# A change to a kernel

A Trainium2 kernel in Tile. Each change is traced through the code before it is run; then its result is given, and at the end why.

## The inputs

From the reference program:

~~~python
D_MODEL = 2048
BATCH = 1
SEQ = 256
DEPTH = 2
A_HEADS = 8
A_HEAD_DIM = 128
A_ROT_DIM = A_HEAD_DIM // 4
IDX_HEADS = 16
IDX_DIM = 64
IDX_ROT_DIM = IDX_DIM // 4
TOPK_MAX = 256
MLA_HEADS = 8
MLA_NOPE = 128
MLA_ROPE = 64
MLA_V = 128
Q_LORA = 512
KV_LORA = 256
FFN_DIM = -(-8 * D_MODEL // (3 * 256)) * 256
ROPE_THETA = 500000.0
MLA_ROPE_THETA = 10000.0
ALPHA = (2 * DEPTH) ** 0.25
BETA = (8 * DEPTH) ** -0.25
LN_EPS = 1e-5
RMS_EPS = 1e-6
Q_BLOCK = 128
SPARSE_Q_BLOCK = 64
A_WIDTH = A_HEADS * A_HEAD_DIM
IN_SIZES = (A_WIDTH, A_WIDTH, A_WIDTH, IDX_HEADS * IDX_DIM, IDX_HEADS, IDX_DIM, Q_LORA, KV_LORA, MLA_ROPE)
IN_COLS = sum(IN_SIZES)
kernel_name = "hybrid_dsa_mla_deepnorm_block"
_drawn_inputs = setup_inputs
def setup_inputs(seed: int = 0) -> dict:
    key = jax.random.key(seed)
    ks = jax.random.split(key, 16)
    f32 = jnp.float32
    nrm = lambda k, shape, scale: jax.random.normal(k, shape, f32) * scale
    mix_width = A_WIDTH + MLA_HEADS * MLA_V
    return {
        "x": jax.random.normal(ks[0], (BATCH, SEQ, D_MODEL), f32),
        "positions": jnp.broadcast_to(jnp.arange(SEQ, dtype=jnp.int32), (BATCH, SEQ)),
        "w_in": nrm(ks[1], (DEPTH, D_MODEL, IN_COLS), D_MODEL ** -0.5),
        "g_cq": 1.0 + nrm(ks[2], (DEPTH, Q_LORA), 0.02),
        "g_ckv": 1.0 + nrm(ks[3], (DEPTH, KV_LORA), 0.02),
        "w_uq": nrm(ks[4], (DEPTH, Q_LORA, MLA_HEADS * (MLA_NOPE + MLA_ROPE)), Q_LORA ** -0.5),
        "w_ukv": nrm(ks[5], (DEPTH, KV_LORA, MLA_HEADS * (MLA_NOPE + MLA_V)), KV_LORA ** -0.5),
        "w_o": nrm(ks[6], (DEPTH, mix_width, D_MODEL), BETA * mix_width ** -0.5),
        "ln1_g": 1.0 + nrm(ks[7], (DEPTH, D_MODEL), 0.02),
        "ln1_b": nrm(ks[8], (DEPTH, D_MODEL), 0.02),
        "w_gate": nrm(ks[9], (DEPTH, D_MODEL, FFN_DIM), D_MODEL ** -0.5),
        "w_up": nrm(ks[10], (DEPTH, D_MODEL, FFN_DIM), D_MODEL ** -0.5),
        "w_down": nrm(ks[11], (DEPTH, FFN_DIM, D_MODEL), BETA * FFN_DIM ** -0.5),
        "ln2_g": 1.0 + nrm(ks[12], (DEPTH, D_MODEL), 0.02),
        "ln2_b": nrm(ks[13], (DEPTH, D_MODEL), 0.02),
    }
def setup_inputs(seed=0):
    import zlib
    import numpy as np
    out = dict(_drawn_inputs(seed))
    spreads = {}
    factors = {'g_cq': 8.0, 'g_ckv': 8.0}
    for name, (base, spread) in spreads.items():
        noise = np.random.default_rng([zlib.crc32(name.encode()), seed]).standard_normal(out[name].shape)
        drawn = base * np.exp(spread * noise) if base else spread * noise
        out[name] = __import__('jax').numpy.asarray(drawn.astype(out[name].dtype))
    for name, factor in factors.items():
        out[name] = (out[name] * factor).astype(out[name].dtype)
    return out
~~~

## The kernel

This version passes the check below. Parts that the changes do not touch are left out, as marked.

~~~python
import math
from contextlib import ExitStack
import numpy as np
import concourse.bass as bass
import concourse.tile as tile
from concourse import mybir
from concourse._compat import with_exitstack
from concourse.masks import make_identity
F32 = mybir.dt.float32
F32R = mybir.dt.float32r
I32 = mybir.dt.int32
AF = mybir.ActivationFunctionType
ALU = mybir.AluOpType
AX = mybir.AxisListType
PSUM = bass.MemoryType.PSUM
P = 128
D = 2048
S = 256
NT = S // P
DEPTH = 2
A_HEADS, A_DIM, A_ROT = 8, 128, 32
I_HEADS, I_DIM, I_ROT = 16, 64, 16
M_HEADS, M_NOPE, M_ROPE, M_V = 8, 128, 64, 128
QL, KVL = 512, 256
FFN = 5632
TOPK = min(256, S // 4)
THETA, M_THETA = 500000.0, 10000.0
ALPHA = (2 * DEPTH) ** 0.25
LN_EPS, RMS_EPS = 1e-5, 1e-6
A_SCALE = A_DIM ** -0.5
M_SCALE = (M_NOPE + M_ROPE) ** -0.5
IW_SCALE = I_HEADS ** -0.5 * I_DIM ** -0.5
BIG = 1e38
MASKED = -3.0e38
TAKEN = -3.4e38
KU = 2
C = 512
NKT = D // P
NFC = FFN // C
RAW = 4
UNITS, MORE = 5, 2
RAWMORE, RAWSUM = 3, 2
HALF = NKT // KU // 2
SOONER = 60
SOON = 200
FIRSTD = 3
T2, T2MORE = 4, 7
QI0, TA, QI1, TB, KA0, QA0, VA0, KA1, QA1, VA1 = range(10)
IN_BLOCKS = [(3072, 512), (4096, 512), (3584, 512), (4608, 400), (1024, 512), (0, 512),
             (2048, 512), (1536, 512), (512, 512), (2560, 512)]
def _freqs():
    def f(theta, rot):
        half = rot // 2
        e = np.float32(-2.0) * np.arange(half, dtype=np.float32) / np.float32(rot)
        return [float(v) for v in np.float32(theta) ** e]
    return f(THETA, A_ROT) + f(M_THETA, M_ROPE)
@with_exitstack
def hybrid_trunk(ctx: ExitStack, tc: tile.TileContext, x, xt_in, pos, w_in, g_cq, g_ckv, w_uq,
                 w_ukv, w_o, ln1_g, ln1_b, ln1_T, w_gu, w_down, ln2_g, ln2_b, ln2_T, out):
    nc = tc.nc
    const = ctx.enter_context(tc.tile_pool(name="const", bufs=1))
    sb = ctx.enter_context(tc.tile_pool(name="sb", bufs=1))
    ps = ctx.enter_context(tc.tile_pool(name="ps", bufs=1, space=PSUM))
    uid = [0]
    def nm(s):
        uid[0] += 1
        return f"{s}{uid[0]}"
    def t8(shape, dt, s):
        return sb.tile(shape, dt, name=nm(s), tag="a8", bufs=10)
    phase = {"name": None, "pool": None, "cm": None, "n": 0}
    def turn(name):
        if phase["cm"] is not None:
            phase["cm"].__exit__(None, None, None)
        phase["cm"] = None
        if name is not None:
            phase["cm"] = tc.tile_pool(name=nm(name), bufs=1)
            phase["pool"] = phase["cm"].__enter__()
        phase["name"] = name
    def pt(shape, dt, s, tag=None, bufs=1):
        assert phase["name"] == "att"
        return phase["pool"].tile(shape, dt, name=nm(s), tag=tag or s, bufs=bufs)
    def t4(shape, dt, s):
        return pt(shape, dt, s, "a4", 8)
    def t2(shape, s, dt=F32):
        if phase["name"] == "att":
            phase["t2"] = phase.get("t2", 0) + 1
            if phase["t2"] * T2MORE % (T2 + T2MORE) < T2MORE:
                return pt(shape, dt, s, "t2", T2MORE)
        return sb.tile(shape, dt, name=nm(s), tag="t2", bufs=T2)
    def small(shape, s, bufs=4):
        return sb.tile(shape, F32, name=nm(s), tag=s, bufs=bufs)
    turns = {}
    def bank(i, s):
        return ps.tile([P, C], F32, name=nm(s), tag=f"b{i}", bufs=1)
    def in_turn(s, first, n):
        turns[s] = turns.get(s, -1) + 1
        return bank(first + turns[s] % n, s)
    def acc():
        return in_turn("acc", 0, 4)
    def trp():
        return in_turn("tr", 4, 2)
    def att():
        return ps.tile([P, 2, C], F32, name=nm("att"), tag="b67", bufs=1)
    mm = nc.tensor.matmul
    def f(ap):
        return ap.bitcast(F32)
    xt = [t8([P, D], F32, "x") for _ in range(NT)]
    xh = [t8([P, NKT, P], F32R, "xh") for _ in range(NT)]
    xl = [t8([P, NKT, P], F32R, "xl") for _ in range(NT)]
    def load_xT(u):
        ks = slice(KU * u, KU * u + KU)
        s = t2([P, NT, KU, P], "xs")
        nc.sync.dma_start(s, xt_in[u])
        for t in range(NT):
            split(xh[t][:, ks, :], xl[t][:, ks, :], s[:, t])
    def load_x():
        for t in range(NT):
            nc.sync.dma_start(xt[t], x[t * P:(t + 1) * P, :])
    ident = const.tile([P, P], F32, name="ident")
    masks = {}
    mhalf = const.tile([P, 1], F32, name="mhalf")
    make_identity(nc, ident)
    def make_masks():
        cmask, selmask = (pt([P, S], F32, s) for s in ("cmask", "selmask"))
        masks.update(c=cmask, sel=selmask)
        nc.gpsimd.memset(cmask, 0.0)
        nc.gpsimd.affine_select(out=cmask[:, P:], in_=cmask[:, P:], compare_op=ALU.is_ge, fill=MASKED,
                                base=0, pattern=[[-1, P]], channel_multiplier=1)
        nc.vector.tensor_scalar(selmask, cmask, 1.0 / 3.0, -BIG, ALU.mult, ALU.add)
    def causal(m, t):
        return m if t else m[:, P:]
    freqs = _freqs()
    NF = len(freqs)
    cosA = const.tile([P, NT, 16], F32, name="cosA")
    cosM = const.tile([P, NT, 32], F32, name="cosM")
    sinA = const.tile([P, NT, 2, 16], F32, name="sinA")
    sinM = const.tile([P, NT, 2, 32], F32, name="sinM")
    def rope_tables():
        work = t2([P, 9, NF], "rope")
        invf = work[:, 8, :]
        for i, v in enumerate(freqs):
            nc.gpsimd.memset(invf[:, i:i + 1], v)
        pos_i = const.tile([P, NT], I32, name="pos_i")
        with nc.allow_non_contiguous_dma(reason="one position per partition"):
            nc.gpsimd.dma_start(pos_i, pos.rearrange("o (t p) -> p (o t)", p=P))
        pos_f = const.tile([P, NT], F32, name="pos_f")
        nc.vector.tensor_copy(pos_f, pos_i)
        a, ab = work[:, 0:2, :], work[:, 6:8, :]
        for t in range(NT):
            nc.vector.tensor_scalar(a[:, t, :], invf, pos_f[:, t:t + 1], None, ALU.mult)
        af = a.rearrange("p t f -> p (t f)")
        k, kh = (work[:, i:i + 2, :].rearrange("p t f -> p (t f)") for i in (2, 4))
# ... lines 153 to 161 left out
        def rounded(dst, src, scale):
            nc.vector.tensor_scalar(dst, src, scale, magic, ALU.mult, ALU.add)
            nc.vector.tensor_scalar(dst, dst, magic, None, ALU.subtract)
        def take(m):
            for c in parts:
                nc.vector.scalar_tensor_tensor(af, m, -c, af, op0=ALU.mult, op1=ALU.add)
        rounded(k, af, 1.0 / two_pi)
        rounded(kh, k, 2.0 ** -11)
        nc.vector.tensor_scalar(kh, kh, 2.0 ** 11, None, ALU.mult)
        nc.vector.tensor_tensor(k, k, kh, op=ALU.subtract)
        for c in parts:
            for m in (kh, k):
                nc.vector.scalar_tensor_tensor(af, m, -c, af, op0=ALU.mult, op1=ALU.add)
        rounded(k, af, 1.0 / two_pi)
        take(k)
        pi = float(np.nextafter(np.float32(math.pi), np.float32(0)))
        nc.vector.tensor_scalar(af, af, pi, -pi, ALU.min, ALU.max)
        hp = const.tile([P, 1], F32, name="hp")
        nc.vector.memset(hp, math.pi / 2)
        nc.vector.scalar_tensor_tensor(ab.rearrange("p t f -> p (t f)"), af, -1.0, af, op0=ALU.mult, op1=ALU.max)
        for c, s, lo, hi in ((cosA, sinA, 0, 16), (cosM, sinM, 16, 48)):
            nc.scalar.activation(c, ab[:, :, lo:hi], AF.Sin, bias=hp, scale=-1.0)
            nc.scalar.activation(s[:, :, 1, :], a[:, :, lo:hi], AF.Sin)
            nc.vector.tensor_scalar(s[:, :, 0, :], s[:, :, 1, :], -1.0, None, ALU.mult)
    def rope(dst, src, nh, hd, rot, cos, sin):
        half = rot // 2
        s3 = src.rearrange("p (h d) -> p h d", d=hd)
        d3 = dst.rearrange("p (h d) -> p h d", d=hd)
        a = t2([P, nh, 2, half], "ra")
# ... lines 191 to 199 left out
    def step(task):
        try:
            task[0] = units_gone[0] + (next(task[1]) or 1)
        except StopIteration:
            tasks.remove(task)
    def tick():
        units_gone[0] += 1
        for task in list(tasks):
            if task in tasks and task[0] <= units_gone[0]:
                step(task)
    def spawn(gen):
        task = [0, gen]
        tasks.append(task)
        step(task)
        return task
    def behind(*before):
        while any(b in tasks for b in before):
            yield 1
    def finish(*ends):
        while any(e in tasks for e in ends):
            for task in list(tasks):
                if any(e in tasks for e in ends):
                    step(task)
    def some(key, have, more):
        if phase["name"] == "more":
            phase[key] = phase.get(key, 0) + 1
            if phase[key] * more % (have + more) < more:
                return phase["pool"], more
        return sb, have
    def load_raw(src, n):
        pool, bufs = some("raw", RAW, RAWMORE)
        raw = pool.tile([P, KU * C], F32, name=nm("raw"), tag="raw", bufs=bufs)
        nc.sync.dma_start(raw[:, :n], src)
        return raw
    def load_sum(a, b):
        raw = phase["pool"].tile([P, KU * C], F32, name=nm("sum"), tag="sum", bufs=RAWSUM)
        nc.sync.dma_start(raw, a)
        nc.gpsimd.dma_start(raw, b, accum_op=ALU.add)
        return raw
    def parts(raw, n, own=None):
        if own is not None:
            wh, wl = own[:, 0], own[:, 1]
        else:
            pool, bufs = some("n", UNITS, MORE)
            wh = pool.tile([P, KU * C], F32R, name=nm("wh"), tag="wh", bufs=bufs)
            wl = pool.tile([P, KU * C], F32R, name=nm("wl"), tag="wl", bufs=bufs)
        nc.scalar.activation(wh[:, :n], raw[:, :n], AF.Copy)
        nc.vector.tensor_tensor(wl[:, :n], raw[:, :n], f(wh[:, :n]), op=ALU.subtract)
        return wh[:, :n].rearrange("p (k c) -> p k c", k=KU), wl[:, :n].rearrange("p (k c) -> p k c", k=KU)
    def load_unit(src, n):
        return parts(load_raw(src, n), n)
    def proj(units, lhs, n, before=None, split_t=None, banks=None):
        o = [bank(i, "acc") for i in banks] if banks else [acc() for _ in range(NT)]
        loaded = []
        last = len(units) - 1
        def go(t, u):
            (wh, wl), ks = loaded[u], units[u][1]
            for j, k in enumerate(ks):
                h, l = lhs(t, k)
                a, b = wh[:, j, :n], wl[:, j, :n]
                first, final = u == 0 and j == 0, u == last and j == len(ks) - 1
                mm(o[t][:, :n], h, a, start=first, stop=False)
                mm(o[t][:, :n], h, b, start=False, stop=False)
                mm(o[t][:, :n], l, a, start=False, stop=final)
        for u, (src, ks) in enumerate(units):
            if before is not None:
                before(u)
            loaded.append(load_unit(src, src.shape[-1]))
            for t in range(1 if split_t else NT):
                go(t, u)
            tick()
        if split_t:
            split_t()
            for u in range(len(units)):
                go(1, u)
                tick()
        return o
    def transpose4(srcs, psum):
        for i, s in enumerate(srcs):
            nc.tensor.transpose(psum[:, i * P:(i + 1) * P], s, ident)
    def split(hi, lo, src):
        nc.scalar.activation(hi, src, AF.Copy)
        nc.vector.tensor_tensor(lo, src, f(hi), op=ALU.subtract)
    def xlhs(xh, xl):
        return lambda t, k: (xh[t][:, k, :], xl[t][:, k, :])
    def moments(y):
        st = small([P, D // C, 6], "bnst")
        for c in range(D // C):
            nc.vector.bn_stats(st[:, c, :], y[:, c * C:(c + 1) * C])
        mv = small([P, 2], "bnmv")
        nc.vector.bn_aggr(mv, st.rearrange("p c s -> p (c s)"))
        rs = small([P, 1], "bnrs")
        ve = small([P, 1], "bnve")
        nc.vector.tensor_scalar(ve, mv[:, 1:2], LN_EPS, None, ALU.add)
        nc.gpsimd.tensor_tensor(rs, ve, mhalf, op=ALU.pow)
        return mv[:, 0:1], rs
    def normalise(y, m):
        mu, rs = m
        for c in range(D // C):
            sl = slice(c * C, (c + 1) * C)
            nc.vector.tensor_scalar(y[:, sl], y[:, sl], mu, rs, ALU.subtract, ALU.mult)
            yield c, sl
    def norm_T(gbT, y, hi, lo, wait):
        for _ in normalise(y, moments(y)):
            pass
        yield wait
        pair = att()
        for c in range(D // C):
# ... lines 308 to 317 left out
    def load_gbT(src):
        gbT = sb.tile([P, 2, NKT], F32, name=nm("gbT"), tag="gbT", bufs=2)
        nc.gpsimd.dma_start(gbT, src)
        return gbT
    def load_gb(g, b, sl):
        gc, bc = t2([P, C], "g"), t2([P, C], "b")
        nc.gpsimd.dma_start(gc, g[sl].partition_broadcast(P))
        nc.gpsimd.dma_start(bc, b[sl].partition_broadcast(P))
        return gc, bc
    def affine(g, b, c, by=None):
        sl = slice(c * C, (c + 1) * C)
        gc, bc = load_gb(g, b, sl)
        for v in (gc, bc) if by else ():
            nc.scalar.activation(v, v, AF.Copy, scale=by)
        for t in range(NT):
            nc.vector.tensor_tensor(xt[t][:, sl], xt[t][:, sl], gc, op=ALU.mult)
            nc.vector.tensor_tensor(xt[t][:, sl], xt[t][:, sl], bc, op=ALU.add)
    def gains():
        g, b, b2 = (t8([P, D], F32, s) for s in ("gall", "ball", "ball"))
        for d, v in ((g, ln2_g), (b, ln2_b), (b2, ln2_b)):
            nc.gpsimd.dma_start(d, v[DEPTH - 1].partition_broadcast(P))
        return g, b, b2
# ... lines 340 to 344 left out
        def store(v, c0, n, queue=nc.sync):
            queue.dma_start(out[t * P:(t + 1) * P, c0:c0 + n], v)
# ... lines 347 to 370 left out
    def softmax_head(lg, t, n):
        mx = small([P, 1], "mx")
        nc.vector.tensor_reduce(mx, lg, axis=AX.X, op=ALU.max, negate=True)
        sm = small([P, 1], "sm")
        nc.scalar.activation(lg, lg, AF.Exp, bias=mx, accum_out=sm)
        rc = small([P, 1], "rc")
        nc.vector.reciprocal(rc, sm)
        nc.vector.tensor_scalar(lg, lg, rc, None, ALU.mult)
    def attend(logits_of, scale, bias, v_of, oh, ol, h0):
        lgs = []
        lp = att()
        logits_of(h0, [[lp[:, j, 0:P], lp[:, j, P:3 * P]] for j in range(2)])
        for t in range(NT):
            n = P * (t + 1)
            lg = t2([P, 2, n], "lg")
            nc.vector.scalar_tensor_tensor(lg, lp[:, :, t * P:t * P + n], scale,
                                           bias[t].unsqueeze(1).to_broadcast([P, 2, n]), op0=ALU.mult, op1=ALU.add)
            for j in range(2):
                softmax_head(lg[:, j, :], t, n)
            lgs.append(lg)
        yield 3
        prs = []
        for j in range(2):
            tp = trp()
            transpose4([lgs[0][:, j, :], lgs[1][:, j, 0:P], lgs[1][:, j, P:]], tp)
            pr = t2([P, 3 * P], "pr")
            nc.scalar.activation(pr, tp[:, :3 * P], AF.Copy)
            prs.append(pr)
        yield 1
        op = trp()
        for j, pr in enumerate(prs):
            v0, v1 = v_of(h0 + j)
            ov = op[:, j * S:(j + 1) * S]
            mm(ov, v0, pr[:, 0:S], start=True, stop=False)
            mm(ov[:, P:], v1, pr[:, S:], start=False, stop=True)
        split(oh.rearrange("p j t -> p (j t)"), ol.rearrange("p j t -> p (j t)"), op)
    def layer(l, xh, xl, norms, last):
        xk = xlhs(xh, xl)
        def in_chunk(b, before=None, split_t=None):
            n = IN_BLOCKS[b][1]
            return proj([(w_in[b][l, u], range(u * KU, (u + 1) * KU)) for u in range(NKT // KU)], xk, n,
                        before, split_t)
        def transpose_out(s, dst):
            tp = trp()
            transpose4([s[:, j * P:(j + 1) * P] for j in range(4)], tp)
            nc.scalar.activation(dst, tp.rearrange("p (k t) -> p k t", k=4), AF.Copy)
# ... lines 417 to 429 left out
        def dup_rope(src, cos, sin, rot):
            s = t2([P, 2, 64], "dup")
            nc.scalar.activation(s[:, 0, :], src, AF.Copy)
            rope(s[:, 0, :], src, 1, 64, rot, cos, sin)
            nc.vector.tensor_copy(s[:, 1, :], s[:, 0, :])
            return s
        def dup_T(s, tp):
            transpose4([s.rearrange("p a b -> p (a b)")], tp)
        def dup_out(dst, t, tp):
            nc.scalar.activation(dst[:, t * P:(t + 1) * P], tp[:, :P], AF.Copy)
# ... lines 440 to 450 left out
        def rms(src, n, g):
            y = t2([P, n], "rn")
            ss = small([P, 1], "ss")
            nc.scalar.activation(y, src, AF.Square, accum_out=ss)
            ve = small([P, 1], "rve")
            nc.gpsimd.tensor_scalar(ve, ss, 1.0 / n, RMS_EPS, ALU.mult, ALU.add)
            rs = small([P, 1], "rrs")
            nc.gpsimd.tensor_tensor(rs, ve, mhalf, op=ALU.pow)
            nc.vector.scalar_tensor_tensor(y, src, rs, g, op0=ALU.mult, op1=ALU.mult)
            return y
        def rms_T(y, n, tp):
            transpose4([y[:, i * P:(i + 1) * P] for i in range(n // P)], tp)
        def rms_out(n, dst, t, tp):
            tv = tp[:, :n].rearrange("p (k t) -> p k t", t=P)
            with tc.high_priority(offset=SOON):
                split(dst[:, 0, :, t * P:(t + 1) * P], dst[:, 1, :, t * P:(t + 1) * P], tv)
        def tb_post(o):
            gq = t2([P, QL], "gq")
            gk = t2([P, KVL], "gk")
            nc.gpsimd.dma_start(gq, g_cq[l].partition_broadcast(P))
            nc.gpsimd.dma_start(gk, g_ckv[l].partition_broadcast(P))
            ckv = t2([P, NT, KVL], "ckv")
            sd = []
            for t in range(NT):
                nc.scalar.activation(cq[t][:, 432:512], o[t][:, 0:80], AF.Copy)
                nc.scalar.activation(ckv[:, t, :], o[t][:, 80:336], AF.Copy)
                sd.append(dup_rope(o[t][:, 336:400], cosM[:, t], sinM[:, t], M_ROPE))
            ys = [(rms(ckv[:, t, :], KVL, gk), rms(cq[t], QL, gq)) for t in range(NT)]
            yield 3
            for t, (yk, yq) in enumerate(ys):
                if t:
                    yield 2
                tp, tq = trp(), trp()
                rms_T(yk, KVL, tp[:, P:])
                dup_T(sd[t], tp)
                rms_T(yq, QL, tq)
                rms_out(KVL, ckvT, t, tp[:, P:])
                dup_out(kpT, t, tp)
                rms_out(QL, cqT, t, tq)
        def indexer():
            yield from behind(p_ta, p_qi0, p_qi1)
            score = [pt([P, P * (t + 1)], F32, f"score{t}") for t in range(NT)]
            for t in range(NT):
                n = P * (t + 1)
                per = C // n
                for h0 in range(0, I_HEADS, 2 * per):
# ... lines 497 to 508 left out
                    for j in range(per):
                        for r in range(2):
                            h = h0 + 2 * j + r
                            nc.vector.scalar_tensor_tensor(
                                score[t], rl[r][:, j, :], wi[t][:, h:h + 1],
                                causal(masks["c"], t) if h == 0 else score[t], op0=ALU.mult, op1=ALU.add)
                    yield 2
            for t in range(NT):
                for _ in range(TOPK // 8):
                    m8 = small([P, 8], "m8")
                    nc.vector.max(m8, score[t])
                    nc.vector.match_replace(score[t], m8, score[t], TAKEN)
                    yield 1
                nc.vector.tensor_scalar(bias[t], score[t], (MASKED + TAKEN) / 2, BIG, ALU.is_le, ALU.mult)
                nc.vector.tensor_tensor(bias[t], bias[t], causal(masks["sel"], t), op=ALU.add)
        def cqk(t, k):
            return cqT[:, 0, k, t * P:(t + 1) * P], cqT[:, 1, k, t * P:(t + 1) * P]
        def ckk(t, k):
            return ckvT[:, 0, k, t * P:(t + 1) * P], ckvT[:, 1, k, t * P:(t + 1) * P]
        def nope_T(dst, blocks, nk, rhs):
            us = [load_unit(b, KU * C) for b in blocks]
            for hp in range(2):
                o = acc()
                for j in range(2):
                    h = 2 * hp + j
                    ov = o[:, j * S:(j + 1) * S]
                    for k in range(nk):
                        wh, wl = (m[:, k % KU, h * P:(h + 1) * P] for m in us[k // KU])
                        mm(ov, wh, rhs[:, 0, k, :], start=k == 0, stop=False)
                        mm(ov, wh, rhs[:, 1, k, :], start=False, stop=False)
                        mm(ov, wl, rhs[:, 0, k, :], start=False, stop=k == nk - 1)
                nc.scalar.activation(dst[:, 2 * hp:2 * hp + 2, :].rearrange("p j t -> p (j t)"), o, AF.Copy)
                if hp or nk > KU:
                    tick()
        oT = {}
        def mla_half(hf):
            qn = t4([P, 4, S], F32, "qn")
            kn = t4([P, 4, S], F32, "kn")
            vb = t4([P, NT, C], F32, "vb")
            nope_T(qn, [w_uq[hf][l, u] for u in range(2)], QL // P, cqT)
            nope_T(kn, [w_ukv[hf][l, 0]], KVL // P, ckvT)
            o = proj([(w_ukv[2 + hf][l, 0], range(2))], ckk, C)
            for t in range(NT):
                nc.scalar.activation(vb[:, t, :], o[t], AF.Copy)
            return qn, kn, vb
        def mla_attend(hp, m, wait, *before):
            yield wait
            yield from behind(*before)
            qn, kn, vb = m
            if "B" not in oT:
                oT["B"] = [t8([P, M_HEADS, S], F32R, "oB") for _ in range(2)]
            def logits(h0, dst):
                ts = [slice(t * P, (t + 1) * P) for t in range(NT)]
                for j in range(2):
                    for t in range(NT):
                        h = (h0 + j) % 4
                        mm(dst[j][t], qn[:, h, ts[t]], kn[:, h, :P * (t + 1)], start=t == 0, stop=False)
                for t in range(NT):
                    for j in range(2):
                        pr = slice(64 * j, 64 * j + 64)
                        mm(dst[j][t], qpT[pr, h0 // 2, ts[t]], kpT[pr, :P * (t + 1)], start=False, stop=t == NT - 1)
            h0 = 2 * hp
            yield from attend(logits, M_SCALE, [causal(masks["c"], t) for t in range(NT)],
                              lambda h: (vb[:, 0, (h % 4) * P:(h % 4 + 1) * P], vb[:, 1, (h % 4) * P:(h % 4 + 1) * P]),
                              oT["B"][0][:, h0:h0 + 2, :], oT["B"][1][:, h0:h0 + 2, :], h0)
        def dsa_qk(b):
            dst = t4([P, 4, S], F32, "qk")
            o = in_chunk(b)
            return dst, spawn(heads_T(o, 4, A_DIM, A_ROT, [cosA[:, t] for t in range(NT)],
                                      [sinA[:, t] for t in range(NT)], dst))
        def dsa_v(b):
            va = t4([P, NT, C], F32, "va")
            o = in_chunk(b)
            for t in range(NT):
                nc.scalar.activation(va[:, t, :], o[t], AF.Copy)
            return va
        def dsa_attend(hp, kaT, qaT, va, wait, *before):
            yield wait
            yield from behind(*before)
            if "A" not in oT:
                oT["A"] = [t8([P, A_HEADS, S], F32R, "oA") for _ in range(2)]
            def logits(h0, dst):
                for j in range(2):
                    for t in range(NT):
                        h = (h0 + j) % 4
                        mm(dst[j][t], qaT[:, h, t * P:(t + 1) * P], kaT[:, h, :P * (t + 1)], start=t == 0,
                           stop=t == NT - 1)
            h0 = 2 * hp
            yield from attend(logits, A_SCALE, bias,
                              lambda h: (va[:, 0, (h % 4) * P:(h % 4 + 1) * P], va[:, 1, (h % 4) * P:(h % 4 + 1) * P]),
                              oT["A"][0][:, h0:h0 + 2, :], oT["A"][1][:, h0:h0 + 2, :], h0)
        def aff(c):
            if l:
                affine(ln2_g[l - 1], ln2_b[l - 1], c)
        qi_whole = t8([P, I_HEADS // 2, S], F32, "qiT")
        qiT = [qi_whole[:, 0:4, :], qi_whole[:, 4:8, :]]
        if l == 0:
            turn("att")
            o = in_chunk(QI0, load_xT)
            nc.gpsimd.memset(mhalf, -0.5)
            make_masks()
            rope_tables()
        else:
            o = in_chunk(QI0, None, lambda: finish(*norms))
            turn("att")
            make_masks()
        p_qi0 = spawn(heads_T(o, 8, I_DIM, I_ROT, cosI, sinI, qiT[0]))
        kiT, kpT = pt([P, S], F32, "kiT"), pt([P, S], F32, "kpT")
        wi = [pt([P, I_HEADS], F32, "wi", bufs=2) for _ in range(NT)]
        cq = [pt([P, QL], F32, "cq", bufs=2) for _ in range(NT)]
        cqT = t8([P, 2, QL // P, S], F32R, "cqT")
        ckvT = t4([P, 2, KVL // P, S], F32R, "ckvT")
        qpT = t4([P, M_HEADS // 2, S], F32, "qpT")
        bias = [pt([P, P * (t + 1)], F32, f"selb{t}") for t in range(NT)]
        o = in_chunk(TA)
        p_ta = spawn(ta_post(o))
        o = in_chunk(QI1)
        p_qi1 = spawn(heads_T(o, 8, I_DIM, I_ROT, cosI, sinI, qiT[1]))
        p_ix = spawn(indexer())
        o = in_chunk(TB)
        p_tb = spawn(tb_post(o))
        if l == 0:
            load_x()
        ka, p_ka = dsa_qk(KA0)
        finish(p_tb)
        o = proj([(w_uq[2][l, u], range(u * KU, (u + 1) * KU)) for u in range(QL // P // KU)], cqk, C)
        p_qp = spawn(heads_T(o, M_HEADS, M_ROPE, M_ROPE, [cosM[:, t] for t in range(NT)],
                             [sinM[:, t] for t in range(NT)], qpT))
        m = mla_half(0)
        b = [spawn(mla_attend(0, m, 1, p_qp)), spawn(mla_attend(1, m, 4, p_qp))]
        qa, p_qa = dsa_qk(QA0)
        va = dsa_v(VA0)
        finish(*b)
        a = [spawn(dsa_attend(i, ka, qa, va, 1 + 3 * i, p_ix, p_ka, p_qa)) for i in range(2)]
        m = mla_half(1)
        ka, p_ka = dsa_qk(KA1)
        b = [spawn(mla_attend(2 + i, m, 1 + 3 * i)) for i in range(2)]
        aff(0)
        aff(1)
# ... lines 648 to 650 left out
        va = dsa_v(VA1)
        finish(*a, *b)
        a = [spawn(dsa_attend(2 + i, ka, qa, va, 1 + 3 * i, p_ka, p_qa)) for i in range(2)]
        def olhs(t, k):
            g, h = ("A", k) if k < A_HEADS else ("B", k - A_HEADS)
            return tuple(m[:, h, t * P:(t + 1) * P] for m in oT[g])
        first = [8, 10, 12, 14, 0, 2]
        for c in range(D // C):
            o = proj([(w_o[l, c, k // KU], range(k, k + KU)) for k in first], olhs, C)
            for t in range(NT):
                sl = xt[t][:, c * C:(c + 1) * C]
                nc.vector.scalar_tensor_tensor(sl, sl, ALPHA, o[t], op0=ALU.mult, op1=ALU.add)
        finish(*a)
        def many(shape):
            return phase["pool"].tile(shape, F32R, name=nm("many"), tag="many", bufs=1)
        def last_pass(unit, ks, lhs, then):
            us = []
            two = many([P, 2, 2, KU * C])
            for c in range(D // C):
                own = two[:, c] if c < 2 else t8([P, 2, KU * C], F32R, "own")
                us.append([load_unit(unit(c, ks[0]), KU * C), parts(load_raw(unit(c, ks[1]), KU * C), KU * C, own)])
            for t in range(NT):
                for c in range(D // C):
                    o = acc()
                    for i, k0 in enumerate(ks):
                        wh, wl = us[c][i]
                        for j in range(KU):
                            h, lo = lhs(t, k0 + j)
                            mm(o, h, wh[:, j, :], start=i == 0 and j == 0, stop=False)
                            mm(o, h, wl[:, j, :], start=False, stop=False)
                            mm(o, lo, wh[:, j, :], start=False, stop=i == len(ks) - 1 and j == KU - 1)
                        tick()
                    sl = xt[t][:, c * C:(c + 1) * C]
                    with tc.high_priority(offset=SOON):
                        nc.vector.tensor_tensor(sl, sl, o, op=ALU.add)
                then(t)
        turn("more")
        gbT = load_gbT(ln1_T[l])
        xh, xl, norms = [], [], []
        def then(t):
            xh.append(t8([P, NKT, P], F32R, "xh"))
            xl.append(t8([P, NKT, P], F32R, "xl"))
            norms.append(spawn(norm_T(gbT, xt[t], xh[t], xl[t], 5 if t else 6)))
        last_pass(lambda c, k: w_o[l, c, k // KU], [4, 6], olhs, then)
        xk = xlhs(xh, xl)
        def gu(i, fc, split_t=None):
            return proj([(w_gu[i][l, fc, u], range(u * KU, (u + 1) * KU)) for u in range(NKT // KU)], xk, C,
                        None, split_t)
        sums = {}
        def sum_operands():
            few = t8([P, 4, 2, 2, P], F32R, "few")
            for k0, n, where in ((4, 4, many([P, 4, 2, 4, P])), (2, 2, few)):
                def x(t, i):
                    ks = slice(k0 + i * NKT // 2, k0 + i * NKT // 2 + n)
                    v = t2([P, n, P], "av")
                    nc.vector.tensor_tensor(v, f(xh[t][:, ks, :]), f(xl[t][:, ks, :]), op=ALU.add)
                    return v
                def diff(i, y, z):
                    v = t2([P, n, P], "sv")
                    nc.vector.tensor_tensor(v, y, z, op=ALU.subtract)
                    hi, lo = where[:, i, 0], where[:, i, 1]
                    split(hi, lo, v)
                    for k in range(n):
                        sums[f"s{i + 1}", k0 + k] = hi[:, k, :], lo[:, k, :]
                    return v
                a21 = x(1, 0)
                s1 = diff(0, a21, x(1, 1))
                a11 = x(0, 0)
                s2 = diff(1, a11, s1)
                diff(2, a21, a11)
                diff(3, x(0, 1), s2)
        def slhs(name):
            return lambda k: sums[name, k]
        def hidden(gs, us, hT, wait):
            s = phase["pool"].tile([P, NT, C], F32, name=nm("silu"), tag="silu", bufs=1) if isinstance(gs, list) else gs
            for t in range(NT):
                nc.scalar.activation(s[:, t, :], gs[t] if isinstance(gs, list) else gs[:, t, :], AF.Silu)
            if isinstance(us, list):
                for t in range(NT):
                    nc.vector.tensor_tensor(s[:, t, :], s[:, t, :], us[t], op=ALU.mult)
            else:
                nc.vector.tensor_tensor(s, s, us, op=ALU.mult)
            yield wait
            for t in range(NT):
                tp = bank(2 + t, "tr")
                transpose4([s[:, t, j * P:(j + 1) * P] for j in range(4)], tp)
                tv = tp.rearrange("p (k t) -> p k t", k=4)
                split(hT[:, 0, :, t * P:(t + 1) * P], hT[:, 1, :, t * P:(t + 1) * P], tv)
        BANKS = {"c11": 4, "c21": 5, "p1": 0, "p5": 1, "p6": 2, "p7": 3}
        INTO = {"p2": "c11", "p4": "c21", "p3": "c12"}
        def gate_up(fc, order, between):
            o, begun = {}, set()
            def passes(name, lhs, ks, w, final):
                if name not in o:
                    if name in BANKS:
                        o[name] = bank(BANKS[name], "gu_" + name)
                    else:
                        pair = o["up"] = att()
                        o["c12"], o["c22"] = pair[:, 0, :], pair[:, 1, :]
                for j, k in enumerate(ks):
                    h, l = lhs(k)
                    a, b = w[0][:, j, :], w[1][:, j, :]
                    end = final and j == len(ks) - 1
                    mm(o[name], h, a, start=name not in begun, stop=False)
                    begun.add(name)
                    mm(o[name], h, b, start=False, stop=False)
                    mm(o[name], l, a, start=False, stop=end)
            def token(t):
                return lambda k: xk(t, k)
            def unit(u):
                return range(u * KU, (u + 1) * KU)
            def plain_quad(u, first, lastz):
                for i, col in enumerate(("c11 c21", "c12 c22")):
                    vs = (u, u + HALF)
                    ws = [load_unit(w_gu[i][l, fc, v], KU * C) for v in vs] if first else [None, None]
                    for a in range(2):
                        for b in range(2):
                            t, j = (a, b) if first else (b, a)
                            if ws[j] is None:
                                ws[j] = load_unit(w_gu[i][l, fc, vs[j]], KU * C)
                            name = col.split()[t]
                            passes(name, token(t), unit(vs[j]), ws[j], lastz and i == 1 and a == b == 1)
                        tick()
            def wino_quad(u, final):
                ADD, SUB = ALU.add, ALU.subtract
                r12 = load_sum(w_gu[1][l, fc, u], w_gu[1][l, fc, u + HALF])
                r11, r21, r22 = (load_raw(w_gu[i][l, fc, v], KU * C) for i, v in ((0, u), (0, u + HALF), (1, u + HALF)))
                def p(i, lhs, raw, ks):
                    w = parts(raw, KU * C)
                    name = INTO.get(i, i)
                    passes(name, lhs, ks, w, final)
                def on(d, x, y, op):
                    with tc.high_priority(offset=SOONER):
                        nc.vector.tensor_tensor(d, x, y, op=op)
                if final:
                    e = phase["pool"].tile([P, NT, C], F32, name=nm("e"), tag="e", bufs=1)
                    g = phase["pool"].tile([P, NT, C], F32, name=nm("g"), tag="silu", bufs=1)
                lo_, hi_ = unit(u), unit(u + HALF)
                p("p1", token(0), r11, lo_)
                if final:
                    with tc.high_priority(offset=SOONER):
                        nc.scalar.activation(e[:, 0, :], o["p1"], AF.Copy)
                p("p2", token(0), r21, hi_)
                if final:
                    on(g[:, 0, :], e[:, 0, :], o["c11"], ADD)
                tick()
                p("p3", slhs("s4"), r22, lo_)
                nc.vector.tensor_tensor(r11, r12, r11, op=ADD)
                p("p6", slhs("s2"), r11, lo_)
                if final:
                    on(e[:, 0, :], o["p6"], e[:, 0, :], SUB)
                tick()
                nc.vector.tensor_tensor(r21, r11, r21, op=ADD)
                p("p7", slhs("s3"), r12, lo_)
                if final:
                    on(e[:, 1, :], e[:, 0, :], o["p7"], ADD)
                nc.vector.tensor_tensor(r22, r11, r22, op=SUB)
                p("p4", token(1), r21, hi_)
                if final:
                    on(g[:, 1, :], o["c21"], e[:, 1, :], SUB)
                    on(e, e, o["up"], ADD)
                tick()
                p("p5", slhs("s1"), r22, lo_)
                if final:
                    on(e, e, o["p5"].unsqueeze(1).to_broadcast([P, NT, C]), ADD)
                tick()
                if final:
                    return g, e
            lastp = max(i for i, q in enumerate(order) if q[0] == "plain")
            for i, (kind, u) in enumerate(order):
                if kind == "plain":
                    plain_quad(u, i == 0, i == lastp)
                else:
                    r = wino_quad(u, i == len(order) - 1)
                if i == 0 and between:
                    between()
            return r
        def down_lhs(hTs):
            def lhs(t, k):
                h, j = hTs[k // 4], k % 4
                return h[:, 0, j, t * P:(t + 1) * P], h[:, 1, j, t * P:(t + 1) * P]
            return lhs
        def down(pair, cols):
            fcs, hTs = [h[0] for h in pair], [h[1] for h in pair]
            finish(*[h[2] for h in pair])
            per = C // P // KU
            for i, c in enumerate(cols):
                o = proj([(w_down[l, c, per * fcs[0] + u], range(u * KU, (u + 1) * KU))
                          for u in range(per * len(fcs))], down_lhs(hTs), C, None, None, (0, 1) if i % 2 else (2, 3))
                for t in range(NT):
                    d = t2([P, C], "d")
                    nc.scalar.activation(d, o[t], AF.Copy)
                    nc.gpsimd.dma_start(xt[t][:, c * C:(c + 1) * C], d, accum_op=ALU.add)
        def behind_ffn(t):
            if last:
                with tc.high_priority(offset=SOON):
                    ms.append(moments(xt[t]))
            else:
                then(t)
        held = []
        def spawn_hidden(fc, g, u):
            hT = t8([P, 2, 4, S], F32R, "hT")
            wait = 3 if fc + 1 < FIRSTD else 8 if fc + 1 < NFC else 6
            held.append((fc, hT, spawn(hidden(g, u, hT, wait))))
        def down_half(fc):
            down(held[:2], (0, 1) if fc % 2 else (2, 3))
            if fc % 2 == 0:
                del held[:2]
        def finish_hidden():
            finish(*[h[2] for h in held])
        ORDER = {1: "NSNS", 2: "NSNS"}
        UNIT = {"NSNS": (0, 2, 1, 3), "SSNS": (1, 2, 0, 3)}
        g = gu(0, 0, lambda: finish(*norms))
        affine(ln1_g[l], ln1_b[l], 0, ALPHA)
        u = gu(1, 0)
        sum_operands()
        affine(ln1_g[l], ln1_b[l], 1, ALPHA)
        spawn_hidden(0, g, u)
        for fc in range(1, NFC):
            order = ORDER.get(fc, "SSNS")
            if fc >= FIRSTD:
                down_half(fc)
                finish_hidden()
            g, u = gate_up(fc, [({"N": "plain", "S": "wino"}[k], v) for k, v in zip(order, UNIT[order])],
                           finish_hidden if fc < FIRSTD else None)
            if fc < FIRSTD:
                affine(ln1_g[l], ln1_b[l], fc + 1, ALPHA)
            spawn_hidden(fc, g, u)
        xh, xl, norms, ms = [], [], [], []
        if last:
            gb = gains()
        else:
            gbT = load_gbT(ln2_T[l])
        down(held[:2], range(D // C))
        finish(held[2][2])
        turns["acc"] = 1
        u0 = C // P // KU * (NFC - 1)
        last_pass(lambda c, k: w_down[l, c, u0 + k // KU], [0, KU], down_lhs([held[2][1]]), behind_ffn)
        if last:
            for t in range(NT):
# ... lines 891 to 893 left out
    for l in range(DEPTH):
        xh, xl, norms = layer(l, xh, xl, norms, l == DEPTH - 1)
    turn(None)
def _blocks(w, cols):
    L, K, _ = w.shape
    w = w[:, :, cols].reshape(L, K // (KU * P), KU, P, -1)
    return np.ascontiguousarray(w.transpose(0, 1, 3, 2, 4)).reshape(L, K // (KU * P), P, -1)
def kernel(**inputs):
    import concourse.bacc as bacc
    from concourse.bass_utils import run_bass_kernel_spmd
    a = {k: np.asarray(v) for k, v in inputs.items()}
    arrays = {}
    nc = bacc.Bacc("TRN2", target_bir_lowering=False, num_devices=1)
    def given(name, v):
        v = np.ascontiguousarray(v)
        arrays[f"in_{name}_dram"] = v
        return nc.dram_tensor(f"in_{name}_dram", v.shape, mybir.dt.from_np(v.dtype), kind="ExternalInput").ap()
    def columns(w, n):
        return np.stack([_blocks(w, slice(c, c + n)) for c in range(0, w.shape[2], n)], axis=1)
    x = a["x"].reshape(S, D)
    args = [given("x", x), given("xt", x.reshape(NT, P, NKT // KU, KU, P).transpose(2, 4, 0, 3, 1)), given("pos", a["positions"])]
    args.append([given(f"w_in{i}", _blocks(a["w_in"], slice(c, c + n))) for i, (c, n) in enumerate(IN_BLOCKS)])
    args += [given("g_cq", a["g_cq"]), given("g_ckv", a["g_ckv"])]
    q = np.arange(M_HEADS * (M_NOPE + M_ROPE)).reshape(M_HEADS, -1)
    pe = q[:, M_NOPE:]
    args.append([given(f"w_uq{i}", _blocks(a["w_uq"], c.reshape(-1)))
                 for i, c in enumerate((q[:4, :M_NOPE], q[4:, :M_NOPE], pe))])
    kv = np.arange(M_HEADS * (M_NOPE + M_V)).reshape(M_HEADS, -1)
    args.append([given(f"w_ukv{i}", _blocks(a["w_ukv"], c.reshape(-1)))
                 for i, c in enumerate((kv[:4, :M_NOPE], kv[4:, :M_NOPE], kv[:4, M_NOPE:], kv[4:, M_NOPE:]))])
    args.append(given("w_o", columns(a["w_o"], C)))
    args += [given("ln1_g", a["ln1_g"]), given("ln1_b", a["ln1_b"])]
# ... lines 926 to 930 left out
    args.append(nc.dram_tensor("out_0_dram", (S, D), F32, kind="ExternalOutput").ap())
    with tile.TileContext(nc) as tc:
        hybrid_trunk(tc, *args)
    r = run_bass_kernel_spmd(nc, [arrays], core_ids=[0])
    return r.results[0]["out_0_dram"].reshape(1, S, D)
~~~

## The check

Each version is built for the chip and then run in the instruction-level simulator with its race detector on. The run must end, and the outputs must be finite and agree with the reference within bounds. A version can fail by a data race, a semaphore race, a deadlock, NaN or inf, wrong values, a read of memory that it has not written, or a refusal by the build. The simulator fills memory that was never written with NaN and refuses most reads of bytes that still belong to an earlier tile. Tile gives a tile its slot at its first write; tiles of one tag take their slots in the order in which the code first writes them, while other ready work may be reordered; a deadlock over slots is found when the kernel is built.

## Change 1, to the kernel above

~~~diff
--- before.py
+++ after.py
@@ -39,12 +39,13 @@
 NFC = FFN // C
 RAW = 4
 UNITS, MORE = 5, 2
-RAWMORE, RAWSUM = 3, 2
+RAWMORE, RAWSUM = 4, 2
 HALF = NKT // KU // 2
 SOONER = 60
 SOON = 200
 FIRSTD = 3
-T2, T2MORE = 4, 7
+T2, T2MORE = 4, 6
+ALLFROM, EARLY = 4, 0
 QI0, TA, QI1, TB, KA0, QA0, VA0, KA1, QA1, VA1 = range(10)
 IN_BLOCKS = [(3072, 512), (4096, 512), (3584, 512), (4608, 400), (1024, 512), (0, 512),
              (2048, 512), (1536, 512), (512, 512), (2560, 512)]
@@ -61,6 +62,7 @@
     const = ctx.enter_context(tc.tile_pool(name="const", bufs=1))
     sb = ctx.enter_context(tc.tile_pool(name="sb", bufs=1))
     ps = ctx.enter_context(tc.tile_pool(name="ps", bufs=1, space=PSUM))
+    hbm = ctx.enter_context(tc.tile_pool(name="hbm", bufs=1, space=bass.MemoryType.DRAM))
     uid = [0]
     def nm(s):
         uid[0] += 1
@@ -597,6 +599,33 @@
             yield from attend(logits, A_SCALE, bias,
                               lambda h: (va[:, 0, (h % 4) * P:(h % 4 + 1) * P], va[:, 1, (h % 4) * P:(h % 4 + 1) * P]),
                               oT["A"][0][:, h0:h0 + 2, :], oT["A"][1][:, h0:h0 + 2, :], h0)
+        ready = {}
+        def presums():
+            for fc in range(ALLFROM, NFC):
+                u = EARLY
+                def load(i, v):
+                    d = pt([P, KU * C], F32, "q", bufs=4)
+                    nc.gpsimd.dma_start(d, w_gu[i][l, fc, v])
+                    return d
+                b12, b22 = load(1, u), load(1, u + HALF)
+                yield 1
+                b11 = load(0, u)
+                yield 1
+                b21 = load(0, u + HALF)
+                yield 3
+                nc.vector.tensor_tensor(b12, b12, b22, op=ALU.add)
+                nc.vector.tensor_tensor(b11, b12, b11, op=ALU.add)
+                yield 1
+                nc.vector.tensor_tensor(b22, b11, b22, op=ALU.subtract)
+                nc.vector.tensor_tensor(b21, b11, b21, op=ALU.add)
+                yield 1
+                ready[fc] = {}
+                for i, (name, v) in enumerate((("p7", b12), ("p6", b11), ("p5", b22), ("p4", b21))):
+                    d = hbm.tile([P, KU * C], F32, name=nm("q"), tag=f"{l}_{fc}_{name}", bufs=1)
+                    nc.gpsimd.dma_start(d, v)
+                    ready[fc][name] = d
+                    if i % 2:
+                        yield 2
         def aff(c):
             if l:
                 affine(ln2_g[l - 1], ln2_b[l - 1], c)
@@ -629,6 +658,7 @@
         p_tb = spawn(tb_post(o))
         if l == 0:
             load_x()
+        early = spawn(presums())
         ka, p_ka = dsa_qk(KA0)
         finish(p_tb)
         o = proj([(w_uq[2][l, u], range(u * KU, (u + 1) * KU)) for u in range(QL // P // KU)], cqk, C)
@@ -684,6 +714,7 @@
                     with tc.high_priority(offset=SOON):
                         nc.vector.tensor_tensor(sl, sl, o, op=ALU.add)
                 then(t)
+        finish(early)
         turn("more")
         gbT = load_gbT(ln1_T[l])
         xh, xl, norms = [], [], []
@@ -697,9 +728,8 @@
             return proj([(w_gu[i][l, fc, u], range(u * KU, (u + 1) * KU)) for u in range(NKT // KU)], xk, C,
                         None, split_t)
         sums = {}
-        def sum_operands():
-            few = t8([P, 4, 2, 2, P], F32R, "few")
-            for k0, n, where in ((4, 4, many([P, 4, 2, 4, P])), (2, 2, few)):
+        def sum_operands(*groups):
+            for k0, n, where in groups:
                 def x(t, i):
                     ks = slice(k0 + i * NKT // 2, k0 + i * NKT // 2 + n)
                     v = t2([P, n, P], "av")
@@ -771,9 +801,10 @@
                             name = col.split()[t]
                             passes(name, token(t), unit(vs[j]), ws[j], lastz and i == 1 and a == b == 1)
                         tick()
-            def wino_quad(u, final):
+            def wino_quad(u, final, made):
                 ADD, SUB = ALU.add, ALU.subtract
-                r12 = load_sum(w_gu[1][l, fc, u], w_gu[1][l, fc, u + HALF])
+                if not made:
+                    r12 = load_sum(w_gu[1][l, fc, u], w_gu[1][l, fc, u + HALF])
                 r11, r21, r22 = (load_raw(w_gu[i][l, fc, v], KU * C) for i, v in ((0, u), (0, u + HALF), (1, u + HALF)))
                 def p(i, lhs, raw, ks):
                     w = parts(raw, KU * C)
@@ -795,33 +826,42 @@
                     on(g[:, 0, :], e[:, 0, :], o["c11"], ADD)
                 tick()
                 p("p3", slhs("s4"), r22, lo_)
-                nc.vector.tensor_tensor(r11, r12, r11, op=ADD)
-                p("p6", slhs("s2"), r11, lo_)
+                if made:
+                    r6, r7, r4, r5 = (load_raw(ready[fc][i], KU * C) for i in ("p6", "p7", "p4", "p5"))
+                else:
+                    nc.vector.tensor_tensor(r11, r12, r11, op=ADD)
+                    r6, r7, r4, r5 = r11, r12, r21, r22
+                p("p6", slhs("s2"), r6, lo_)
                 if final:
                     on(e[:, 0, :], o["p6"], e[:, 0, :], SUB)
                 tick()
-                nc.vector.tensor_tensor(r21, r11, r21, op=ADD)
-                p("p7", slhs("s3"), r12, lo_)
+                if not made:
+                    nc.vector.tensor_tensor(r21, r11, r21, op=ADD)
+                p("p7", slhs("s3"), r7, lo_)
                 if final:
                     on(e[:, 1, :], e[:, 0, :], o["p7"], ADD)
-                nc.vector.tensor_tensor(r22, r11, r22, op=SUB)
-                p("p4", token(1), r21, hi_)
+                if not made:
+                    nc.vector.tensor_tensor(r22, r11, r22, op=SUB)
+                p("p4", token(1), r4, hi_)
                 if final:
                     on(g[:, 1, :], o["c21"], e[:, 1, :], SUB)
-                    on(e, e, o["up"], ADD)
+                    if lastp is None:
+                        on(e[:, 0, :], e[:, 0, :], o["c12"], ADD)
+                    else:
+                        on(e, e, o["up"], ADD)
                 tick()
-                p("p5", slhs("s1"), r22, lo_)
+                p("p5", slhs("s1"), r5, lo_)
                 if final:
                     on(e, e, o["p5"].unsqueeze(1).to_broadcast([P, NT, C]), ADD)
                 tick()
                 if final:
                     return g, e
-            lastp = max(i for i, q in enumerate(order) if q[0] == "plain")
+            lastp = max((i for i, q in enumerate(order) if q[0] == "plain"), default=None)
             for i, (kind, u) in enumerate(order):
                 if kind == "plain":
                     plain_quad(u, i == 0, i == lastp)
                 else:
-                    r = wino_quad(u, i == len(order) - 1)
+                    r = wino_quad(u, i == len(order) - 1, kind == "made")
                 if i == 0 and between:
                     between()
             return r
@@ -830,7 +870,7 @@
                 h, j = hTs[k // 4], k % 4
                 return h[:, 0, j, t * P:(t + 1) * P], h[:, 1, j, t * P:(t + 1) * P]
             return lhs
-        def down(pair, cols):
+        def down(pair, cols, between=None):
             fcs, hTs = [h[0] for h in pair], [h[1] for h in pair]
             finish(*[h[2] for h in pair])
             per = C // P // KU
@@ -841,6 +881,8 @@
                     d = t2([P, C], "d")
                     nc.scalar.activation(d, o[t], AF.Copy)
                     nc.gpsimd.dma_start(xt[t][:, c * C:(c + 1) * C], d, accum_op=ALU.add)
+                if i == 0 and between:
+                    between()
         def behind_ffn(t):
             if last:
                 with tc.high_priority(offset=SOON):
@@ -852,26 +894,28 @@
             hT = t8([P, 2, 4, S], F32R, "hT")
             wait = 3 if fc + 1 < FIRSTD else 8 if fc + 1 < NFC else 6
             held.append((fc, hT, spawn(hidden(g, u, hT, wait))))
+        def first_operands():
+            sum_operands((0, 2, phase["pool"].tile([P, 4, 2, 2, P], F32R, name=nm("few"), tag="few", bufs=1)))
         def down_half(fc):
-            down(held[:2], (0, 1) if fc % 2 else (2, 3))
+            down(held[:2], (0, 1) if fc % 2 else (2, 3), first_operands if fc == ALLFROM - 1 else None)
             if fc % 2 == 0:
                 del held[:2]
         def finish_hidden():
             finish(*[h[2] for h in held])
-        ORDER = {1: "NSNS", 2: "NSNS"}
-        UNIT = {"NSNS": (0, 2, 1, 3), "SSNS": (1, 2, 0, 3)}
+        ORDER = {1: "NSNS", 2: "NSNS", 3: "SSNS"}
+        UNIT = {"NSNS": (0, 2, 1, 3), "SSNS": (1, 2, 0, 3), "SSQS": (1, 2, EARLY, 3)}
         g = gu(0, 0, lambda: finish(*norms))
         affine(ln1_g[l], ln1_b[l], 0, ALPHA)
         u = gu(1, 0)
-        sum_operands()
+        sum_operands((4, 4, many([P, 4, 2, 4, P])), (2, 2, t8([P, 4, 2, 2, P], F32R, "few")))
         affine(ln1_g[l], ln1_b[l], 1, ALPHA)
         spawn_hidden(0, g, u)
         for fc in range(1, NFC):
-            order = ORDER.get(fc, "SSNS")
+            order = ORDER.get(fc, "SSQS")
             if fc >= FIRSTD:
                 down_half(fc)
                 finish_hidden()
-            g, u = gate_up(fc, [({"N": "plain", "S": "wino"}[k], v) for k, v in zip(order, UNIT[order])],
+            g, u = gate_up(fc, [({"N": "plain", "S": "wino", "Q": "made"}[k], v) for k, v in zip(order, UNIT[order])],
                            finish_hidden if fc < FIRSTD else None)
             if fc < FIRSTD:
                 affine(ln1_g[l], ln1_b[l], fc + 1, ALPHA)
@@ -903,7 +947,7 @@
     from concourse.bass_utils import run_bass_kernel_spmd
     a = {k: np.asarray(v) for k, v in inputs.items()}
     arrays = {}
-    nc = bacc.Bacc("TRN2", target_bir_lowering=False, num_devices=1)
+    nc = bacc.Bacc("TRN2", target_bir_lowering=False, num_devices=1, dynamic_dma_scratch_size=4096)
     def given(name, v):
         v = np.ascontiguousarray(v)
         arrays[f"in_{name}_dram"] = v
~~~

### Trace

1. The hunks in order.
- Constants: `RAWMORE` 3→4, `T2MORE` 7→6, `ALLFROM, EARLY = 4, 0`.
- New DRAM pool `hbm`.
- `presums`: tag "q" (4 slots) in the "att" pool, GpSimd loads and stores, four VectorE ops, DRAM tiles in `ready[fc]`.
- `spawn(presums())` after `tb_post`; `finish(early)` before `turn("more")`.
- `sum_operands` takes its groups as arguments.
- `wino_quad` gains `made`: four `load_raw` from `ready`; with `lastp is None` only `c12` (bank 6) is added.
- `down` gains `between`; `first_operands` fills the new tag "few" for k = 0, 1.
- Order "SSQS", units (1, 2, 0, 3), for fc 4 to 10.
- `dynamic_dma_scratch_size=4096`.

2. Does SBUF hold? The Trainium skill, "SBUF — State Buffer", gives 224 KiB per partition less the descriptor scratch: about 208 KiB before, about 220 KiB now.
- `sb`: a8 81920, t2 8192, raw 16384, wh and wl 40960, gbT 256, bnst 384, ten small tags at 4×32 = 1280. Sum 149376.
- `const`: 512+128+256+256+512+4×32 = 1792.
- "more" before: raw 12288, sum 8192, wh/wl 16384, many 16384, silu 4096, e 4096 = 61440. Total 212608, just under the old limit, which agrees with the passing code.
- "more" now: one more raw 4096, plus few 4×2×2×128×4 = 8192, gives 73728. Total 224896, just under the new limit.
- "att" now: a4 32768, t2 12288, q 16384, masks 2048, scores 1536, kiT/kpT 2048, wi 128, cq 4096, selb 1536 = 72832. Total 224000, about 1,100 spare.
Both phases fit on the printed tiles; `ta_post`, `heads_T` and `indexer` are partly left out.

3. Does the 4096 B scratch overflow? It holds 256 descriptors of 16 B per ring partition. A [128, 1024] fp32 GpSimd DMA without `accum_op` has 128 contiguous rows, 8 data descriptors plus one per engine. The most scattered printed one, `pos_i`, has 256 elements, about 16 per engine. Each is far below 256. How several DMAs in flight share the ring, the Trainium skill does not say.

4. Do the presums equal the in-place values? Old path: r12 = gu1[u] + gu1[u+4]; r11 ← r12 + r11 (p6); r21 ← r11 + r21 (p4); r22 ← r11 − r22 (p5); p7 takes r12. `presums`: `b12 = b12 + b22`, `b11 = b12 + b11`, `b22 = b11 - b22`, `b21 = b11 + b21`, stored as p7, p6, p5, p4 respectively. `r6, r7, r4, r5` are loaded in the order `("p6", "p7", "p4", "p5")`, which matches. `b22` is overwritten only after its read in the first add. `u = EARLY = 0` agrees with `UNIT["SSQS"][2]`. All operands are fp32 in SBUF or DRAM, with no cast.

5. Can tag "q" deadlock? fc = 4 takes four slots: b12, b22, b11, b21. The stores of b12 and b11, then b22 and b21, are all traced before fc = 5's first `load`, so each slot's releasing reader comes ahead of the next writer. fc = 7 and fc = 10 repeat this. `pt` asserts phase "att": the spawn follows `turn("att")` in both layers and `finish(early)` drains the generator before `turn("more")`, which also fills `ready[4..10]`.

6. Is the DRAM round trip ordered? The writer is `nc.gpsimd.dma_start(d, v)`, the reader `nc.sync.dma_start(raw[:, :n], src)` on another queue. The Trainium skill, "DMA: Bandwidth & Descriptors", warns that only the completion semaphore orders two DMAs. Here `d` is `hbm.tile(...)`, a pool tile whose accesses Tile tracks, and the tag `f"{l}_{fc}_{name}"` is unique: 2×7×4 = 56 tiles, each written once in full and read once. The dependency is recorded on the tile.

7. Do `sums` exist for k = 0, 1? The made quad reads `slhs("s1".."s4")` over `lo_ = unit(0)`. `down_half(3)` runs since 3 ≥ `FIRSTD`, with `fc == ALLFROM - 1`, so `first_operands` runs after column 0 and writes `where[:, i, 0/1]` for i = 0..3. `x(t, 1)` reads k 8..9, equal to `hi_ = unit(0 + HALF)` with `HALF` = 4. `xh, xl` are rebound only after the fc loop, so these are the FFN inputs. First read is at fc = 4.

8. t2 slots in `first_operands`: phase "more" has the 4 `sb` slots. Live sets: {a21, x, s1}, {a21, s1, a11, s2}, {a21, a11, s2, v}, {s2, x, v}; peak 4. The two "d" tiles ahead are released by their accumulate DMAs, which need nothing from `sum_operands`, and the pending `hidden` task uses no t2. Four slots suffice.

9. PSUM for "SSQS". The first quad opens p1 (bank 0), c11 (4), c12 (pair, bank 6), p6 (2), p7 (3), c21 (5), p5 (1), each through `start=name not in begun`. The Trainium skill, "PSUM — Partial Sum Buffer", says a first matmul clears the bits of its own bank only; each group has its own. `c22` is written only by `plain_quad`, so bank 7 stays unwritten. Is it read? `lastp` is None, bound before the first call, so `on(e[:, 0, :], e[:, 0, :], o["c12"], ADD)` replaces the read of `o["up"]`. `e[:, 1, :]` was formed from `e[:, 0, :]` before this add, so it omits only the absent plain part. One PSUM input per instruction. For fc 1 to 3 `lastp` is 2 and `c22` is written.

10. Raw slots. `n * 4 % 8 < 4` alternates between two tags of 4. The made quad takes r11, r21, r22, all consumed by p1 to p3, then four more, two per tag. Removing the three VectorE ops removes only in-place edges on r11, r21, r22, which have no later reader on that path. No shortage.

11. t2 in "att" at 4 + 6. `n * 6 % 10 < 6` sends n ≡ 1, 3 (mod 5) to `sb`. The printed peak is `tb_post` at the second `rms(ckv…)`: gq, gk, ckv, two dup, three rn = 8 live. With one temporary per `rope`, offsets are 0,1,2,3,5,7,8,9, residues counted 2,1,2,2,1; any pair two apart holds 2 to 4, leaving 4 to 6 for the other tag. With two temporaries the counts are 2,3,1,1,1, again 2 to 4. Both fit, at some phases with no slot to spare. Whether `indexer` or `heads_T` holds a t2 tile across a yield there is in lines left out.

12. Weighing. No printed line gives a certain fault. The possible ones, in order of meeting: a slot deadlock from `T2MORE = 6` or a space refusal with about 200 B and 1,100 B spare, both at build, then the smaller descriptor ring. The riskiest new access is the reload of `ready[fc]` on the sync queue, closed by `hbm.tile(...)` with a unique tag; next is the half-written pair, closed by `if lastp is None`. The version is expected to pass.

Verdict before the run: it passes the check (chance of passing: 72 in 100).

### Result

The version passed the check. It also gave the right result on a Trainium2 chip.

## Why change 1 passed

A near version read memory that it had not written, or went out of bounds:

~~~text
RuntimeError: Attempt to read data for psum tensor att1220_5632 (id: 158) accessed memory that's potentially conflicting with
  - att1110_5120 (line 105, id: 145)
~~~

From that version to this one:

~~~diff
--- before.py
+++ after.py
@@ -846,5 +846,8 @@
                 if final:
                     on(g[:, 1, :], o["c21"], e[:, 1, :], SUB)
-                    on(e, e, o["up"], ADD)
+                    if lastp is None:
+                        on(e[:, 0, :], e[:, 0, :], o["c12"], ADD)
+                    else:
+                        on(e, e, o["up"], ADD)
                 tick()
                 p("p5", slhs("s1"), r5, lo_)
~~~

The exposed place is the two-bank PSUM tile `pair = o["up"] = att()`. Its halves are `c12` and `c22`. By the code, `c22` is written only in `plain_quad`; `wino_quad` reaches only `c12`, through `INTO["p3"]`. The new order "SSQS" for fc 4 to 10 has no plain quad, so the second bank is never written under this tile. `lastp = max(..., default=None)` detects that, and `if lastp is None: on(e[:, 0, :], e[:, 0, :], o["c12"], ADD)` reads only the written bank. Nothing is lost: the p3 product belongs to `e[:, 0, :]` alone.

The near version kept `on(e, e, o["up"], ADD)`, which reads both banks. The message names a read of `att1220_5632` conflicting with `att1110_5120`, an earlier `att()` tile in the single slot of tag "b67". The message does not name the bank, but the diff settles it: the passing version still reads `c12` and drops only the read of `c22`, so the conflicting bytes are the `c22` bank. The rule comes from the check and the message: the simulator refuses most reads of bytes that still belong to an earlier tile. On a chip the stale bank would be added into `e[:, 1, :]` (not run).

The full read stays for fc 1 to 3, where `lastp` is 2 and `plain_quad` writes `c22` first.

The trace in hindsight. The forecast was right. Step 9 decided it: `c22` unwritten under "SSQS", read avoided by `if lastp is None`. Step 12 ranked this second, behind the DRAM reload; the near version failed exactly here.

Step 2 counts "ten small tags at 4×32 = 1280"; the printed code shows ten beside bnst, so the sums 224896 and 224000 recount, but they omit left-out tiles. Steps 3 and 11 rested on an assumed ring size and on temporaries guessed for left-out `rope` lines.

The pass settles space, the `T2MORE = 6` slots and the reload order; the chip run settles the 4096 B scratch for these inputs.

To carry over. When a change drops one kind of step from a schedule, list the PSUM regions that only this step wrote, and check that every later read of a multi-bank tile is narrowed to the banks still written.
